# A change to a kernel

A Trainium2 kernel in raw Bass. Each change is traced through the code before it is run; then its result is given, and at the end why.

## The inputs

From the reference program:

~~~python
D_MODEL = 1024
BATCH = 1
SEQ = 512
DEPTH = 1
CHUNK = 64
N_META = 16
DN_HEADS = 8
DN_DK = 128
DN_DV = 256
DN_CONV = 4
DN_QK = DN_HEADS * DN_DK
DN_V = DN_HEADS * DN_DV
SB_HEADS = 8
SB_DH = 128
SB_W = SB_HEADS * SB_DH
SB_BLOCK = 128
D_FF = -(-8 * D_MODEL // (3 * 256)) * 256
PROJ_WIDTH = 2 * DN_QK + 2 * DN_V + 2 * DN_HEADS + 3 * SB_W + 2 * D_MODEL
RMS_EPS = 1e-6
L2_EPS = 1e-6
DEPTH_2 = 2
N_MIXERS = 3
GRID_W = 64
EPS = 1e-6
N_HEADS = 16
HEAD_DIM = D_MODEL // N_HEADS
N_KV_HEADS = 4
Q_BLOCK = 128
ROPE_THETA = 10000.0
HY_ORDER = 2
HY_EMB_DIM = 33
HY_FILTER_WIDTH = 64
HY_FAST_DECAY = 0.3
HY_SLOW_DECAY = 1.5
HY_TARGET = 1e-2
S5_GROUP = 16
S5_GROUPS = D_MODEL // S5_GROUP
S5_STATE = 64
S5_DT_MIN = 1e-3
S5_DT_MAX = 1e-1
D_FF_2 = 2816
_drawn_inputs = setup_inputs
def setup_inputs(seed=0):
    out = dict(first_inputs(seed))
    for name, value in second_inputs(seed + 1).items():
        if name != "x":
            out[name + "_2"] = value
    return out
def setup_inputs(seed=0):
    import zlib
    import numpy as np
    out = dict(_drawn_inputs(seed))
    spreads = {}
    factors = {'norm_mix_gain': 3.544,
     'dn_out_norm_gain': 7.885,
     'sb_q_norm_gain': 8.0,
     'sb_k_norm_gain': 8.0,
     'norm_ffn_gain': 3.778,
     'norm1_g_2': 5.568,
     'norm2_g_2': 8.0,
     'final_g_2': 2.96,
     'attn_q_gain_2': 8.0,
     'attn_k_gain_2': 8.0,
     'hy_conv_b_2': 5.709,
     'hy_f_b1_2': 4.761,
     'hy_f_b2_2': 3.686,
     'hy_f_freq_2': 8.0,
     'ffn_conv_b_2': 8.0}
    for name, (base, spread) in spreads.items():
        noise = np.random.default_rng([zlib.crc32(name.encode()), seed]).standard_normal(out[name].shape)
        drawn = base * np.exp(spread * noise) if base else spread * noise
        out[name] = __import__('jax').numpy.asarray(drawn.astype(out[name].dtype))
    for name, factor in factors.items():
        out[name] = (out[name] * factor).astype(out[name].dtype)
    return out
~~~

## The kernel

This version passes the check below. Parts that the changes do not touch are left out, as marked.

~~~python
from contextlib import ExitStack
import numpy as np
import concourse.bass as bass
from concourse import mybir
F32 = mybir.dt.float32
F32R = mybir.dt.float32r
ALU = mybir.AluOpType
ACT = mybir.ActivationFunctionType
AX = mybir.AxisListType
ds = bass.ds
P = 128
D = 1024
KD = D // P
SEQ = 512
# ... lines 15 to 17 left out
NT = SEQ // P
# ... lines 19 to 52 left out
def tables():
# ... lines 54 to 84 left out
    by_parity = np.concatenate([t[0::2], t[1::2]])
# ... lines 86 to 98 left out
def build(nc, A, out, stop=None):
    ctx = ExitStack()
    with ctx:
# ... lines 102 to 128 left out
        ident, triu, tril, pair_ones, vis_neg, dup0, dup1, rot = (square[:, n * P:(n + 1) * P] for n in range(8))
# ... lines 130 to 140 left out
        def cols(name, n, count):
# ... lines 142 to 182 left out
        S = fresh("S", HEADS, DV)
# ... lines 184 to 190 left out
        for g in range(2):
            group.append(dict(
# ... lines 193 to 200 left out
                sm=fresh(f"sm{g}", 8, G4)))
# ... lines 202 to 250 left out
        U = fresh("U", 3 * KD, SEQ)
        ZL = at("ZL", [KD, SEQ], work, dtype=F32R)
        ZH = at("ZH", [KD, SEQ], work + KD * SEQ, dtype=F32R)
        UP_AT = here[0]
        UP = fresh("UP", 2, SEQ + 2)
        PM = fresh("PM", 2, NT, SEQ)
        XZ = fresh("XZ", 4, SEQ)
        AS = fresh("AS", SEQ)
        YT = at("YT", [2, SEQ], UP_AT)
# ... lines 260 to 271 left out
        YF = fresh("YF", 2, 4, SEQ)
        ZK = fresh("ZK", NT, SEQ)
# ... lines 274 to 276 left out
        KP = fresh("KP", 2, 4, SEQ)
        YB = fresh("YB", 4, SEQ)
        assert here[0] <= hn_at - KD * T
        OUT = at("OUT", [NT, D], work)
        ps = ctx.enter_context(nc.psum_tensor("ps", [P, 8, 512], F32))
# ... lines 282 to 321 left out
        y_conv, y_f, y_ab, y_pm, y_n, y_rn = sem("y_conv"), sem("y_f"), sem("y_ab"), sem("y_pm"), sem("y_n"), sem("y_rn")
        y_t, y_tc, y_k, y_kc, y_kp = sem("y_t"), sem("y_tc"), sem("y_k"), sem("y_kc"), sem("y_kp")
        y_dft, y_zc, y_x, y_cb, y_y, y_inv, y_z = sem("y_dft"), sem("y_zc"), sem("y_x"), sem("y_cb"), sem("y_y"), sem("y_inv"), sem("y_z")
# ... lines 325 to 327 left out
        class Gemm:
# ... lines 329 to 361 left out
            def buf(self, t):
                return (self.f0 + t) % 2
# ... lines 364 to 403 left out
        def pe_tile(pe, gm, i, r, m, x, wide_t=False, ready=None):
            t = 2 * r + m
            b = gm.buf(t)
# ... lines 407 to 443 left out
        hy_out = Gemm(w_cols(A["hy_w_out_2"][0], 0), 4, KD)
# ... lines 445 to 447 left out
        def taken(eng, gm, i, t):
            eng.wait_ge(acc_free[gm.buf(t)], i * (gm.turn // 2) + gm.freed(t))
        def acc_in(eng, gm, i, t):
            eng.wait_ge(acc_ready, i * (2 * R) + gm.ready(t))
            return gm.buf(t)
# ... lines 453 to 492 left out
        def norm_add(dve, u, k):
# ... lines 494 to 496 left out
            dve.tensor_tensor(x, x, ps[:, 1 + k % 2 * 2, :], ALU.add).then_inc(n_add, 1)
        def norm_dve(dve, u, x, gain, n, shift=None):
            hi_all, lo_all, y_all = normed(n)
            def lo(k):
                dve.wait_ge(n_hi, KD * u + k + 1)
                y = y_all[:, k, :]
                if shift:
                    ins = dve.scalar_tensor_tensor(lo_all[:, k, :], y, shift(k), hi_all[:, k, :], ALU.add, ALU.subtract)
                else:
                    ins = dve.tensor_tensor(lo_all[:, k, :], y, hi_all[:, k, :], ALU.subtract)
# ... lines 507 to 532 left out
        def pe_gemm_pair(pe, gm, x, ready=None, after=None):
# ... lines 534 to 537 left out
            for i, slabs in turns:
                for u, r, m in gm.units(len(slabs)):
                    t, q = u // 2, u % 2
                    b = gm.buf(t)
# ... lines 542 to 556 left out
        def pool_split(pool, gm):
            for i, slabs in turns_of(gm):
                seen = set()
                for u, r, m in gm.units(len(slabs)):
                    if r not in seen:
                        pool.wait_ge(slot_full[gm.slot(r)], i * (16 * gm.parts * R // 2) + gm.full(r))
                        seen.add(r)
                    w, hi, lo = gm.view(r)[:, :, m * P:(m + 1) * P], gm.half(u, 0), gm.half(u, 1)
                    first, second = slice(0, gm.mid), slice(gm.mid, gm.kt)
# ... lines 566 to 569 left out
                    pool.tensor_tensor(lo[:, first, :], w[:, first, :], hi[:, first, :], ALU.subtract).then_inc(split_first, 1)
# ... lines 571 to 573 left out
                    pool.tensor_tensor(lo[:, second, :], w[:, second, :], hi[:, second, :], ALU.subtract).then_inc(split_ready, 1)
        def split_tile(eng, x, hi, lo):
            eng.tensor_copy(hi, x)
            eng.drain()
            return eng.tensor_tensor(lo, x, hi, ALU.subtract)
# ... lines 579 to 581 left out
                return ps[:, b, 0:n]
            c -= SEQ
            return ps[:, b + 1 + c // 416, c % 416:c % 416 + n]
        def sb_cols(x, t):
            return x[:, SB_AT[t]:SB_AT[t] + SEQ - SB_Q[t]]
# ... lines 587 to 593 stand in the diff
        one = lambda ap: ap.rearrange("(j k) -> j k", j=1)
        POOL_SMALL, ACT_SMALL = 16, 16
        def load_rows(eng, done, name, src, twice=False):
            r, n = ROWS[name]
            w = src.shape[-1]
            eng.dma_start(prow[r % P:r % P + n, r // P, 0:w], src).then_inc(done, 16)
            if twice:
                eng.dma_start(prow[r % P:r % P + n, r // P, w:2 * w], src).then_inc(done, 16)
# ... lines 602 to 622 left out
        def ada_dve(dve, i, c):
# ... lines 624 to 626 left out
            for h in range(2):
# ... lines 628 to 631 left out
                else:
# ... lines 633 to 635 left out
                    ins = dve.scalar_tensor_tensor(ads[:, j % 2, :] if k == KD - 1 else acc, w, scale, acc, ALU.mult, ALU.add)
# ... lines 637 to 646 left out
        def _(sp):
# ... lines 648 to 650 left out
            done = []
            for gm in plan:
# ... lines 653 to 669 left out
                if gm is hy_out:
# ... lines 671 to 674 left out
                    sp.wait_ge(y_dft, 2 * UNITS)
                done += [gm.last(r) for r in range(gm.nslab)]
                turns, rest = gm.nslab // R, gm.nslab % R
                for r in range(min(R, gm.nslab)):
                    if gm.s0 + r >= 2:
                        sp.wait_ge(split_ready, done[gm.s0 + r - 2])
                    if gm is hy_out and r == 1:
                        sp.wait_ge(y_inv, UNITS * NT)
# ... lines 683 to 698 left out
        def _(pool):
# ... lines 700 to 725 left out
            pool.tensor_tensor(wabl[:, :, :], wab[:, :, :], wabh[:, :, :], ALU.subtract).then_inc(wab_split, 1)
# ... lines 727 to 767 left out
            def filter_in(u):
                half_d = slice(u % 2 * SEQ, (u % 2 + 1) * SEQ)
# ... lines 770 to 772 left out
            def k_parts(u, f):
                pool.wait_ge(y_kc, 2 * u + f + 1)
                if u:
                    pool.wait_ge(y_cb, 4 * (u - 1) + 2 * f + 2)
                ce, co, se, so = (KS[:, n, :] for n in range(4))
                pool.tensor_tensor(KP[:, f, 0, :], ce, co, ALU.add)
# ... lines 779 to 794 stand in the diff
            filter_in(1)
            k_parts(0, 0)
            k_parts(0, 1)
            y_parts(0, 0)
            pool.wait_ge(y_pm, 2 * NT)
            filter_in(2)
            for u in range(UNITS):
                if u:
# ... lines 803 to 811 stand in the diff
            for gm in (hy_out, fc_in[1], fc_out[1]):
                pool_split(pool, gm)
        @block.tensor
        def _(pe):
# ... lines 816 to 823 left out
            for k in range(KD):
                if k >= 2:
                    pe.wait_ge(t_done, 2 * (k - 1))
                for n in range(NT):
                    mm = pe.transpose(ps[:, k % 2, n * P:(n + 1) * P], xt[:, n, k * P:(k + 1) * P], ident)
                mm.then_inc(t_ready, 1)
                pe.transpose(ps[:, 2 + k % 2, 0:META], mt[:, k * P:(k + 1) * P], ident[0:META, 0:META])\
# ... lines 831 to 834 left out
            for n in range(PT):
                mm = pe.transpose(ps[:, 4 + n // 4, n % 4 * P:(n % 4 + 1) * P], prow[:, n, :], ident)
# ... lines 837 to 851 left out
            for n in range(NT + 1):
                m, c0 = (P, META + n * P) if n < NT else (META, 0)
                pe.transpose(ps[0:m, 6, n * 16:(n + 1) * 16], abT[:, c0:c0 + m], ident[0:16, 0:16])
            pe.matmul(ps[:, 7, 0:16], ones[0:1, :], abrow[:, :], start=True, stop=True).then_inc(ab_ready, 1)
            def v_turn(i, t):
# ... lines 857 to 860 left out
                for c in range(NT):
                    mm = pe.transpose(ps[:, 6, c * P:(c + 1) * P], src[:, META + c * P:META + (c + 1) * P], ident)
                mm.then_inc(vt_ready, 1)
                pe.transpose(ps[0:META, 7, 0:P], src[:, 0:META], ident).then_inc(vt_ready, 1)
# ... lines 865 to 889 left out
            for h in range(HEADS):
                mm = pe.transpose(ps[0:m, 3 + h // 4, h % 4 * P:(h % 4 + 1) * P], KC[:, h, 0:m], ident)
            mm.then_inc(m_pe, 1)
            for l in range(4):
                pe.wait_ge(m_dve, 4 + 3 * l)
                for h in range(HEADS):
                    mm = pe.matmul(ps[0:m, 0, h * m:(h + 1) * m], mlm[:, h, :], my[:, h, :] if l else ident[0:m, 0:m],
# ... lines 897 to 915 left out
            with pe.Fori(0, NT) as c:
# ... lines 917 to 933 left out
                for l in range(LEVELS):
                    for g in range(2):
# ... lines 936 to 941 left out
                        for h in range(G4):
                            mm = pe.matmul(ps[:, b, h * P:(h + 1) * P], G["lm"][:, l % 2, h, :],
                                           G["y"][:, h, :] if l else ident, start=True, stop=True)
                        mm.then_inc(E["prod"], 1)
                        if l == 0:
                            for h in range(G4):
                                mm = pe.transpose(ps[:, b + 1, h * P:(h + 1) * P], G["k"][:, h, :], ident)
# ... lines 949 to 1018 left out
            def sv_turn(t):
# ... lines 1020 to 1023 left out
                pe.transpose(ps[:, 7, 0:P], NSQ[:, t % 2, T - P:T], ident).then_inc(sv_t, 1)
# ... lines 1025 to 1109 left out
            def q_part(n, bank, ks):
                gm, t, _ = GQ_TILES[n]
                if ks[0] == 0:
                    pe.wait_ge(split_first, gm.u0 + t + 1)
                    if n < AHEAD:
                        pe.wait_ge(acc_free[gm.buf(t)], gm.free(t))
                    else:
                        pe.wait_ge(a_done, n)
                for k in ks:
# ... lines 1119 to 1123 left out
                if ks[-1] == KD - 1:
                    mm.then_inc(acc_ready, 1)
            def v_turn_over(t):
                taken(pe, gq_v, 0, t)
                for c in range(NT):
                    mm = pe.transpose(ps[:, 4 + t, c * P:(c + 1) * P], PTB[:, 0, 0, t, c * P:(c + 1) * P], ident)
                mm.then_inc(sv_t, 1)
            def scores(e):
# ... lines 1132 to 1136 left out
                for s in range(2):
                    x = slice(s * HD, (s + 1) * HD)
                    mm = pe.matmul(ps[:, e % 2 * 2 + s, :], QG[x, p, q * P:(q + 1) * P], KDUP[x, p // 2, :], start=True, stop=True)
                mm.then_inc(a_s, 1)
            def turn_over(e):
                for s in range(2):
# ... lines 1143 to 1146 left out
                    for kt in range(NT):
                        mm = pe.transpose(ps[:, 4 + s, kt * P:(kt + 1) * P], PB[:, e % 2, s, kt * P:(kt + 1) * P], ident)
                    mm.then_inc(a_t, 1)
            def weighted(p):
# ... lines 1151 to 1153 left out
                for kt in range(NT):
                    for s in range(2):
                        x = slice(s * HD, (s + 1) * HD)
# ... lines 1157 to 1169 left out
            q_part(2, 2 * gq_q.buf(0), range(KD))
            k_dup(1)
            k_dup(2)
            q_part(3, 2 * gq_q.buf(1), range(4))
            qk_sum(2)
            k_dup(3)
            q_part(3, 2 * gq_q.buf(1), range(4, KD))
# ... lines 1177 to 1210 left out
            even_odd = lambda x, n: x.rearrange("p (h i e) -> p e h i", e=2, h=2)[:, n // 2, n % 2, :]
            def filter_tile(u, t, b):
                if t == 0:
                    pe.wait_ge(y_am, 1)
                    pe.wait_ge(y_w, 48 * (u + 1))
                for s in range(2):
                    mm = pe.matmul(ps[:, b + s, :], even_odd(A1[:, 1 - s, :], t), W3[:, :], start=True, stop=True)
                mm.then_inc(y_f, 1)
# ... lines 1219 to 1223 left out
            for i, slabs in turns_of(hy_in):
                for r in slabs:
                    for m in range(2):
# ... lines 1227 to 1231 left out
                        if n + 1 in FILTER_AT:
# ... lines 1233 to 1235 left out
                            filter_tile(0, t, 4 + t % 2 * 2)
                        if n == FILTER_FROM + 2 * NT:
                            filter_norm(0, 6)
            def turn_in(u):
                if u < 2:
                    pe.wait_ge(y_conv, (u + 1) * NT)
                else:
                    pe.wait_ge(y_z, (u - 1) * NT)
# ... lines 1244 to 1253 stand in the diff
                    pe.wait_ge(y_kc, 2 * u + 1)
                else:
                    pe.wait_ge(y_pm, (u + 1) * NT)
                    if u >= 2:
                        pe.wait_ge(y_rn, u + 1)
                        pe.wait_ge(y_z, (u - 1) * NT)
                fs = slice(f * P, (f + 1) * P)
# ... lines 1261 to 1265 left out
            def z_transform(u, f, norm=None):
                if f:
                    pe.wait_ge(y_x, 2 * u + 1)
                else:
                    pe.wait_ge(y_tc, (u + 1) * NT)
                    if u in (1, 2):
                        pe.wait_ge(y_pm, (u + 2) * NT)
                fs = slice(f * P, (f + 1) * P)
                for s in range(2):
                    for t in range(NT):
                        mm = pe.matmul(ps[:, 4 + s * 2 + t // 2, :], t_fwd[:, s, t, fs], ZK[:, t, :],
                                       start=t % 2 == 0, stop=t % 2 == 1)
                    if s == 0 and norm:
                        filter_norm(norm, 2)
                mm.then_inc(y_dft, 1)
            def filters(u):
# ... lines 1282 to 1292 stand in the diff
                                   start=f + s == 0, stop=f + s == 2)
                return mm
            def inverse(u):
                pe.wait_ge(y_y, 2 * u + 2)
                if u + 2 < UNITS:
                    pe.wait_ge(y_pm, (u + 2) * NT + 1)
                else:
                    pe.wait_ge(y_kc, 2 * UNITS)
                for c in range(NT):
                    if c >= 2 and u + 2 < UNITS:
                        pe.wait_ge(y_z, u * NT + c - 1)
                    for e in range(2):
                        for f in range(2):
# ... lines 1306 to 1314 stand in the diff
            z_transform(0, 0)
            k_transform(0, 1)
            pe.wait_ge(y_kc, 2)
            filter_tile(1, 0, 0)
            filter_tile(1, 1, 2)
            z_transform(0, 1)
            pe.wait_ge(y_pm, NT + 1)
            filter_tile(1, 2, 0)
            pe.wait_ge(y_pm, NT + 2)
            filter_tile(1, 3, 2)
            for u in range(UNITS - 1):
                if u:
                    z_transform(u, 0, u + 1)
                k_transform(u + 1, 0)
                if u:
                    z_transform(u, 1)
                k_transform(u + 1, 1)
# ... lines 1332 to 1337 stand in the diff
                else:
                    z_transform(u + 1, 0)
# ... lines 1340 to 1354 stand in the diff
            norm_pe(pe, 6)
            for n in range(NT):
                for h in range(2):
                    pe.wait_ge(n_out, 6 * KD + (KD if n else 4 * (h + 1)))
                    if n >= 1:
                        pe.wait_ge(f_out, 2 * n + h - 1)
                    for k in range(4):
                        mm = pe.transpose(ps[:, 4 + h, k * P:(k + 1) * P], HS[:, 4 * h + k, n * P:(n + 1) * P], ident)
                    mm.then_inc(f_t, 1)
        @block.scalar
        def _(act):
# ... lines 1366 to 1378 left out
            for part in range(2):
                for name, src in (("gq", A["attn_q_gain_2"]), ("gk", A["attn_k_gain_2"])):
                    r = ROWS[name][0]
                    act.dma_start(prow[r % P:r % P + 1, r // P, part * HD:(part + 1) * HD], src).then_inc(act_small_in, 16)
# ... lines 1383 to 1391 left out
            def conv_in(gm, i, t):
                b = acc_in(act, gm, i, t)
                act.activation(split(xpad[:, t % 2, 3:3 + T]), half(2 * b), ACT.Copy).then_inc(acc_free[b], 1)
# ... lines 1395 to 1401 left out
            act.activation(split(abT[:, :]), half(4, 16), ACT.Copy).then_inc(ab_l, 1)
# ... lines 1403 to 1428 left out
            with act.Fori(0, NT) as c:
# ... lines 1430 to 1437 left out
                for g in range(2):
                    G, E, b = group[g], chunk[g], 4 * g
                    act.activation(G["dt"][:, :, :], G["dt"][:, :, :], ACT.Exp, bias=zero, scale=1.0)
                    act.activation(G["sm"][:, 2:4, :], G["sm"][:, 0:2, :], ACT.Exp, bias=zero, scale=1.0).then_inc(E["expd"], 1)
                for l in range(1, LEVELS):
                    for g in range(2):
                        G, E, b = group[g], chunk[g], 4 * g
                        act.wait_ge(E["prod"], c * LEVELS + l + 1)
                        act.activation(G["lp"][:, 1, :, :], ps[:, b, :].rearrange("p (h n) -> p h n", h=G4), ACT.Copy)\
                            .then_inc(E["pcopy"], 1)
                for g in range(2):
                    G, E, b = group[g], chunk[g], 4 * g
                    act.wait_ge(E["wt"], c + 1)
                    act.activation(G["x"][:, :, :], ps[:, b, :].rearrange("p (h n) -> p h n", h=G4), ACT.Copy, scale=-1.0)\
                        .then_inc(E["nw"], 1)
                for g in range(2):
                    G, E, b = group[g], chunk[g], 4 * g
                    act.wait_ge(E["vn"], c + 1)
                    act.activation(G["lp"][:, :, :, :].rearrange("p a h n -> p a (h n)"), ps[:, b + 2:b + 4, :], ACT.Copy)\
                        .then_inc(E["vnc"], 1)
                for g in range(2):
                    G, E, b = group[g], chunk[g], 4 * g
                    act.wait_ge(E["o"], c + 1)
                    act.activation(VO[:, ds(c, 1), g * G4:(g + 1) * G4, :].rearrange("p c h n -> p (c h n)"),
                                   ps[:, b:b + 2, :].rearrange("p a n -> p (a n)"), ACT.Copy).then_inc(E["oc"], 1)
# ... lines 1463 to 1491 left out
            for i, slabs in groups(act, sb_qk):
                for t in range(2 * R):
# ... lines 1494 to 1497 left out
                    act.activation(split(QSK[:, ds(n, 1), :].rearrange("p a n -> p (a n)")), half(2 * b), ACT.Copy)\
# ... lines 1499 to 1502 left out
            def sb_evac(n):
# ... lines 1504 to 1507 left out
                act.activation(z[:, 0:SEQ], ps[:, 0, :], ACT.Copy, scale=s)
                act.activation(z[:, SEQ:SBW].rearrange("p (a n) -> p a n", a=2), ps[:, 1:3, 0:416], ACT.Copy, scale=s)\
# ... lines 1510 to 1515 left out
            def sb_weights(n):
                for h, x in enumerate((sbz[:, n % 3, 0:SEQ], sbz[:, n % 3, SEQ:SBW])):
                    act.wait_ge(sb_lw, 2 * n + h + 1)
                    act.activation(x, x, ACT.Exp, bias=zero, scale=1.0).then_inc(sb_w, 1)
            def sb_out(n):
                act.wait_ge(sb_o, n + 1)
                act.activation(QSK[:, n, 0:SEQ], ps[:, 6 + n % 2, :], ACT.Copy).then_inc(sb_oc, 1)
            for t in range(KD):
# ... lines 1524 to 1526 left out
                act.activation(split(NSQ[:, t % 2, :]), half(2 * b), ACT.Copy).then_inc(acc_free[b], 1)
# ... lines 1528 to 1538 left out
            act.activation(csil[:, :], cols("c", 0, KD), ACT.Silu).then_inc(silu_c, 1)
# ... lines 1540 to 1547 left out
            def hi_of(gm, n, i, r):
                taken(act, gm, i, 2 * r + 1)
                act.activation(AFH[:, i * R + r, :], ps[:, 1 + r % 2 * 2, :], ACT.Copy).then_inc(f_hi, 1)
# ... lines 1551 to 1560 left out
            def q_in(n):
# ... lines 1562 to 1566 left out
                act.activation(QG[:, place, :], x, ACT.Copy).then_inc(acc_free[b], 1)
# ... lines 1568 to 1573 left out
            def k_both(g):
                act.wait_ge(a_dup, g + 1)
                act.activation(KDUP[:, g, :], ps[:, 4 + g % 2, :], ACT.Copy).then_inc(a_dupc, 1)
            def v_in(t):
                b = acc_in(act, gq_v, 0, t)
                act.activation(PTB[:, 0, 0, t, :], ps[:, 2 * b, :], ACT.Copy).then_inc(acc_free[b], 1)
# ... lines 1580 to 1586 left out
            def turned(e):
# ... lines 1588 to 1590 left out
                for s in range(2):
                    act.wait_ge(a_t, 2 * e + s + 1)
                    act.activation(PTB[:, p % 2, s, :, q * P:(q + 1) * P], ps[:, 4 + s, :].rearrange("p (k n) -> p k n", k=NT), ACT.Copy)\
                        .then_inc(a_tc, 1)
            def heads_hi(p):
                act.wait_ge(a_o, p + 1)
                act.activation(OGH[:, p, :], ps[:, 6, :], ACT.Copy).then_inc(a_oc, 1)
# ... lines 1598 to 1625 left out
            def act_conv_ffn(l, u):
                norm_act(act, u, lambda k: H[:, k, META:T], SEQ, shift_of(l, 1), tile=residual((gq_out, hy_out)[l]))
# ... lines 1628 to 1646 left out
            for i, slabs in turns_of(hy_in):
                for t in range(2 * R):
# ... lines 1649 to 1652 left out
                    act.activation(UP[:, t % 2, 1:SEQ + 1], ps[:, 2 * b, :], ACT.Copy).then_inc(acc_free[b], 1)
                    if n == FILTER_FROM - 3:
                        sin_of(1)
                    if n - 1 in FILTER_AT:
                        filter_abs(0, FILTER_AT[n - 1])
# ... lines 1658 to 1664 stand in the diff
                    act.wait_ge(y_kp, 2 * u + f)
                act.activation(KS[:, :, :], ps[:, 0:4, :], ACT.Copy).then_inc(y_kc, 1)
            def z_even(u, f):
                act.wait_ge(y_dft, 2 * u + f + 1)
                if u or f:
                    act.wait_ge(y_cb, 4 * u + 2 * f)
                act.activation(XZ[:, 0:2, :], ps[:, 4:8:2, :], ACT.Copy).then_inc(y_zc, 1)
            def skipped(u, c):
# ... lines 1673 to 1677 left out
                act.activation(ytmp[:, c % 2, :], U[:, n, :], ACT.Copy, scale=col("skip", u // 2 * KD + n)).then_inc(y_sk, 1)
            def z_hi(u, c):
                n = u % 2 * NT + c
                act.wait_ge(y_z, u * NT + c + 1)
                act.activation(ZH[:, n, :], U[:, n, :], ACT.Copy).then_inc(y_hi, 1)
# ... lines 1683 to 1690 left out
            for u in range(UNITS):
                if 0 < u < UNITS - 1:
                    z_even(u, 0)
                if u + 1 < UNITS:
# ... lines 1695 to 1699 left out
                if u + 1 < UNITS:
                    k_out(u + 1, 1)
                    turned_in(u + 1)
                if u + 2 == UNITS:
# ... lines 1704 to 1706 left out
                if u + 2 < UNITS:
# ... lines 1708 to 1727 left out
        def _(dve):
# ... lines 1729 to 1745 left out
            def conv(gm, i, t, taps):
# ... lines 1747 to 1749 left out
                for j in range(1, 4):
                    dve.drain()
                    ins = dve.scalar_tensor_tensor(y, x[:, j:j + T], taps(j), y, ALU.mult, ALU.add)
# ... lines 1753 to 1762 left out
            dve.tensor_tensor(soft[:, 0, :, 0:8], soft[:, 0, :, 0:8], heads_of(ab[:, 8:16], NT + 1), ALU.add)
# ... lines 1764 to 1767 left out
            dve.scalar_tensor_tensor(soft[:, 0, :, 0:8], soft[:, 0, :, 0:8], 0.0, soft[:, 1, :, 0:8], ALU.max, ALU.add)
# ... lines 1769 to 1798 left out
            dve.tensor_tensor(ml[:, :, :], wide(msm[:, 0, :], m), h16(0), ALU.subtract)
            dve.tensor_tensor(msm[:, 1, :], h16(0)[:, :, m - 1], msm[:, 0, :], ALU.subtract).then_inc(m_dve, 1)
            dve.drain()
            dve.tensor_tensor(ml[:, :, :], ml[:, :, :], heads_of(masks[0:m, 1, 0:m], HEADS), ALU.add).then_inc(m_dve, 1)
# ... lines 1803 to 1807 left out
            for l in range(4):
# ... lines 1809 to 1811 left out
                if l == 0:
                    idn = heads_of(ident[0:m, 0:m], HEADS)
                    dve.tensor_tensor(mx[:, :, :], idn, mlm[:, :, :], ALU.subtract).then_inc(m_dve, 1)
                    dve.tensor_tensor(my[:, :, :], idn, h16(0), ALU.subtract).then_inc(m_dve, 1)
                else:
                    dve.tensor_copy(mp[:, :, :], h16(0)).then_inc(m_dve, 1)
                    dve.wait_ge(m_pe, 2 * l + 2)
                    dve.tensor_tensor(my[:, :, :], my[:, :, :], h16(1), ALU.subtract)
                    dve.tensor_tensor(mx[:, :, :], mx[:, :, :], h16(2), ALU.subtract).then_inc(m_dve, 1)
# ... lines 1821 to 1832 left out
            def stage_decay(c, g):
                G, E, hs = group[g], chunk[g], slice(g * G4, (g + 1) * G4)
                dve.tensor_copy(G["sm"][:, 6, :], b_tok[:, ds(c, 1), hs].rearrange("p c h -> p (c h)"))
                dve.tensor_copy(G["sm"][:, 7, :], g_tok[:, ds(c, 1), hs].rearrange("p c h -> p (c h)"))
                dve.drain()
                dve.tensor_copy(G["gb"][:, :, :], wide(G["sm"][:, 7, :])).then_inc(E["staged"], 1)
            def stage_k(c, g):
                hs = slice(g * G4, (g + 1) * G4)
                dve.tensor_copy(group[g]["k"][:, :, :], KC[:, hs, ds(c * P + META, P)]).then_inc(chunk[g]["staged"], 1)
            def chunk_dve(c, more):
                for g in range(2):
                    G, E, b = group[g], chunk[g], 4 * g
                    dve.wait_ge(E["gates"], c * 2 + 1)
                    dve.tensor_copy(G["sm"][:, 0, :], ps[:, b + 1, 0:G4])
                    dve.drain()
                    dve.tensor_tensor(G["dt"][:, :, :], heads4(b), wide(G["sm"][:, 0, :]), ALU.subtract)
                    dve.tensor_tensor(G["sm"][:, 1, :], heads4(b)[:, :, P - 1], G["sm"][:, 0, :], ALU.subtract)
# ... lines 1850 to 1866 left out
                    dve.tensor_tensor(G["sm"][:, 4, :], G["sm"][:, 6, :], G["sm"][:, 2, :], ALU.mult)
                    dve.scalar_tensor_tensor(G["q"][:, :, :], QC[:, hs, ds(c * P + META, P)], q_scale, G["x"][:, :, :], ALU.mult, ALU.mult)
                    dve.tensor_copy(G["sm"][:, 5, :], G["x"][:, :, P - 1])
                dve.drain()
                idn = heads_of(ident, G4)
                for g in range(2):
# ... lines 1873 to 1876 left out
                    dve.tensor_tensor(G["y"][:, :, :], idn, heads4(b), ALU.subtract).then_inc(E["inv"], 1)
                for g in range(2):
# ... lines 1879 to 1881 left out
                    dve.tensor_tensor(G["k"][:, :, :], heads4(b + 1), wide(G["sm"][:, 3, :]), ALU.mult).then_inc(E["kbg"], 1)
                for l in range(1, LEVELS):
                    for g in range(2):
                        G, E, b = group[g], chunk[g], 4 * g
                        dve.wait_ge(E["delta"], c * (2 * LEVELS - 3) + (2 * l - 1))
                        dve.tensor_tensor(G["y"][:, :, :], G["y"][:, :, :], heads4(b + 2), ALU.subtract).then_inc(E["inv"], 1)
                    for g in range(2 if l < LEVELS - 1 else 0):
                        G, E, b = group[g], chunk[g], 4 * g
                        dve.wait_ge(E["delta"], c * (2 * LEVELS - 3) + 2 * l)
                        dve.tensor_tensor(G["x"][:, :, :], G["x"][:, :, :], heads4(b + 3), ALU.subtract).then_inc(E["inv"], 1)
                for g in range(2):
# ... lines 1893 to 1895 left out
                    dve.tensor_tensor(vb, vsrc, wide(G["sm"][:, 6, :], DV), ALU.mult).then_inc(E["vb"], 1)
# ... lines 1897 to 1907 left out
                        ins = dve.scalar_tensor_tensor(Sh, Sh, G["sm"][:, 5, h:h + 1],
                                                       ps[:, b + 2 + h // 2, h % 2 * DV:(h % 2 + 1) * DV], ALU.mult, ALU.add)
# ... lines 1910 to 1946 left out
            def sb_soft(n):
# ... lines 1948 to 1950 left out
                dve.scalar_tensor_tensor(sbn[:, :], sbz[:, n % 3, :], 0.0, sbe[:, :], ALU.max, ALU.add).then_inc(sb_n, 1)
            def sb_log_w(n):
                z = sbz[:, n % 3, :]
                dve.wait_ge(sb_c, 2 * n + 1)
                dve.tensor_tensor(z[:, 0:SEQ], z[:, 0:SEQ], ps[:, 3, :], ALU.subtract).then_inc(sb_lw, 1)
                rest = z[:, SEQ:SBW].rearrange("p (a n) -> p a n", a=2)
                dve.wait_ge(sb_c, 2 * n + 2)
                dve.tensor_tensor(rest, rest, ps[:, 4:6, 0:416], ALU.subtract).then_inc(sb_lw, 1)
# ... lines 1959 to 1997 left out
            def add_residual(gm, u, gate=None, before=None):
                for t in range(KD):
# ... lines 2000 to 2005 left out
                    if gate is None:
                        dve.tensor_tensor(x, x, ps[:, 2 * b, :], ALU.add).then_inc(acc_free[b], 1)
                    else:
                        dve.scalar_tensor_tensor(x, ps[:, 2 * b, :], gate(t), x, ALU.mult, ALU.add).then_inc(acc_free[b], 1)
# ... lines 2010 to 2013 left out
            def gate_up(gm, n, i, r):
# ... lines 2015 to 2018 left out
                dve.tensor_tensor(AFL[:, j, :], prod, AFH[:, j, :], ALU.subtract).then_inc(f_split, 1)
# ... lines 2020 to 2027 left out
            dve.tensor_tensor(mod[:, :, :].rearrange("p l n -> p (l n)"), ps[:, 4, 0:ADA], cols("ada_b", 0, ADA), ALU.add)
            dve.drain()
            for l in range(2):
                for n, name in enumerate(("norm1", "norm2")):
                    c = (n * 3 + 1) * KD
                    ins = dve.scalar_tensor_tensor(gsc[:, l, n, :], mod[:, l, c:c + KD], 1.0, cols(name, l * KD, KD), ALU.add, ALU.mult)
# ... lines 2034 to 2043 left out
            def rope(n):
# ... lines 2045 to 2049 left out
                dve.tensor_tensor(x, x, rtmp[:, :], ALU.add).then_inc(a_done, 1)
# ... lines 2051 to 2065 left out
            def heads_lo(p):
                dve.wait_ge(a_oc, p + 1)
                dve.tensor_tensor(OGL[:, p, :], ps[:, 6, :], OGH[:, p, :], ALU.subtract).then_inc(split_x, 1)
# ... lines 2069 to 2093 left out
            def dve_conv_ffn(l, u):
                shift_dve(dve, u, l, 1)
                for i, slabs in turns_of(fc_in[l]):
                    for r in slabs:
# ... lines 2098 to 2100 left out
                        dve.tensor_scalar(y, x, dcol(f"fc_w{l}", j + KF), dcol(f"fc_b{l}", j), ALU.mult, ALU.add)
                        dve.drain()
                        dve.scalar_tensor_tensor(y[:, 1:SEQ], x[:, 0:SEQ - 1], dcol(f"fc_w{l}", j), y[:, 1:SEQ], ALU.mult, ALU.add)
                        dve.drain()
                        dve.scalar_tensor_tensor(y[:, 0:SEQ - 1], x[:, 1:SEQ], dcol(f"fc_w{l}", j + 2 * KF), y[:, 0:SEQ - 1],
                                                 ALU.mult, ALU.add).then_inc(acc_free[b], 1)
# ... lines 2107 to 2119 left out
            def sin_arg(n):
# ... lines 2121 to 2123 left out
                dve.tensor_scalar(x, ps[0:m, 7 - n, :], col(("b1", "b2")[n])[0:m], col("freq")[0:m], ALU.add, ALU.mult)
                dve.drain()
                dve.tensor_scalar(k, x, 1.0 / (2.0 * np.pi), rounder, ALU.mult, ALU.add)
                dve.drain()
                dve.tensor_scalar(k, k, rounder, None, ALU.subtract)
                dve.drain()
                dve.scalar_tensor_tensor(x, k, -two_pi_hi, x, ALU.mult, ALU.add)
                dve.drain()
                dve.scalar_tensor_tensor(x, k, -two_pi_lo, x, ALU.mult, ALU.add)
# ... lines 2133 to 2135 left out
            def hyena_conv(i, t):
                n = i * (2 * R) + t
                taken(dve, hy_in, i, t)
                x, y = UP[:, t % 2, :], U[:, n, :]
                dve.tensor_scalar(y, x[:, 0:SEQ], dcol("hy_w", n), dcol("hy_b", n), ALU.mult, ALU.add)
                dve.drain()
                dve.scalar_tensor_tensor(y, x[:, 1:SEQ + 1], dcol("hy_w", n + 3 * KD), y, ALU.mult, ALU.add)
                dve.drain()
                dve.scalar_tensor_tensor(y, x[:, 2:SEQ + 2], dcol("hy_w", n + 6 * KD), y, ALU.mult, ALU.add).then_inc(y_conv, 1)
# ... lines 2145 to 2158 left out
            def filter_sum(u, t):
# ... lines 2160 to 2165 left out
                else:
                    dve.tensor_tensor(x, x, y, ALU.max)
                    dve.drain()
                    dve.tensor_tensor(AS[:, :], AS[:, :], x, ALU.add).then_inc(y_n, 1)
                dve.drain()
            def norm_out(u, b):
                dve.wait_ge(y_f, u * (NT + 1) + NT + 1)
                dve.reciprocal(rn[:, u % 2, :], ps[:, b, 0:NT]).then_inc(y_rn, 1)
            for i, slabs in turns_of(hy_in):
                for t in range(2 * R):
# ... lines 2176 to 2179 left out
                    if n == FILTER_FROM - 2:
                        second_copy()
                    if n in FILTER_AT:
                        filter_out(0, FILTER_AT[n], 4 + FILTER_AT[n] % 2 * 2)
                    if n - 1 in FILTER_AT:
# ... lines 2185 to 2213 stand in the diff
                dve.wait_ge(y_hi, (u - 2) * NT + c + 1)
                dve.tensor_tensor(ZL[:, n, :], U[:, n, :], ZH[:, n, :], ALU.subtract).then_inc(split_x, 1)
            def gated(u, parts):
                for c in range(NT):
                    n = u % 2 * NT + c
                    z, y = U[:, n, :], ytmp[:, c % 2, :]
                    dve.wait_ge(y_sk, u * NT + c + 1)
                    dve.wait_ge(y_inv, u * NT + c + 1)
                    for x, dst in parts(c, pairs(y)):
                        dve.scalar_tensor_tensor(dst, x, rn[:, u % 2, c:c + 1], dst, ALU.mult, ALU.add)
                    dve.drain()
                    dve.tensor_tensor(z, y, U[:, KD + u // 2 * KD + n, :], ALU.mult).then_inc(y_z, 1)
                    if u + 2 < UNITS:
                        filter_sum(u + 2, c)
                    elif c:
                        z_lo(u, c - 1)
# ... lines 2230 to 2236 stand in the diff
            filter_sum(1, 0)
            filter_sum(1, 1)
            filter_out(1, 2, 0)
            filter_out(1, 3, 2)
            multiply(0, 1)
# ... lines 2242 to 2254 stand in the diff
            multiply(2, 0)
# ... lines 2256 to 2262 stand in the diff
            dve.wait_ge(n_rs, 7)
            for k in range(KD):
                dve.scalar_tensor_tensor(HS[:, k, :], H[:, k, META:T], col("final", k), NRS[:, 0:SEQ], ALU.mult, ALU.mult)\
                    .then_inc(n_out, 1)
            for n in range(NT):
# ... lines 2268 to 2285 left out
~~~

## The check

Each version is built for the chip and then run in the instruction-level simulator with its race detector on. The run must end, and the outputs must be finite and agree with the reference within bounds. A version can fail by a data race, a semaphore race, a deadlock, NaN or inf, wrong values, a read of memory that it has not written, or a refusal by the build. The simulator fills memory that was never written with NaN and refuses most reads of bytes that still belong to an earlier tile. The race detector takes semaphore waits and drains, with what follows from them, as order. Queue order serves between TensorE's matmuls and transposes, except in the row-tile case below; on another engine it does not order a compute instruction's write after an earlier compute instruction's read, whatever the distance. It also counts as data races, when nothing orders them, two engines on one PSUM bank and 32-partition quadrant, reads included; two matmuls from different row tiles of one tiling mode into one bank and quadrant; and two Pool instructions in which different Q7 cores both read or both write the same 16 partitions, the cores being counted from each operand's start partition. A wait on an engine's compute instruction covers its earlier compute instructions. Most reads of SBUF or PSUM bytes last written under another tensor's name are refused, padding included.

## Change 1, to the kernel above

~~~diff
--- before.py
+++ after.py
@@ -587,7 +587,8 @@
         FILTER_FROM = 13
         FILTER_AT = {FILTER_FROM + 2 * t: t for t in range(NT)}
         UNITS = 2 * ORDERS
-        LAST_ODD = [2 * hy_out.buf(0), 2 * hy_out.buf(1), 1, 3]
+        LAST_EVEN = [2 * hy_out.buf(0), 2 * hy_out.buf(1), 1, 3]
+        HALVES = (slice(0, SEQ // 2), slice(SEQ // 2, SEQ))
         def y_step(c, l, x=0):
             return c * (2 * LEVELS - 2) + ((2 * l if l else 1) + x)
         tile = lambda ap: ap.rearrange("j (k p) -> (j k) p", p=P)
@@ -779,16 +780,16 @@
                 pool.tensor_tensor(KP[:, f, 1, :], se, so, ALU.add)
                 pool.tensor_tensor(KP[:, f, 2, :], ce, co, ALU.subtract)
                 pool.tensor_tensor(KP[:, f, 3, :], so, se, ALU.subtract).then_inc(y_kp, 1)
-            def y_parts(u, f):
+            def y_parts(u, f, x=slice(0, SEQ), done=0):
                 if u:
                     pool.wait_ge(y_inv, u * NT)
-                c, si, cm, sm = (YB[:, n, :] for n in range(4))
-                pool.wait_ge(y_cb, 4 * u + 2 * f + 1)
-                pool.tensor_tensor(YF[:, f, 0, :], c, cm, ALU.add)
-                pool.tensor_tensor(YF[:, f, 2, :], c, cm, ALU.subtract)
-                pool.wait_ge(y_cb, 4 * u + 2 * f + 2)
-                pool.tensor_tensor(YF[:, f, 1, :], si, sm, ALU.subtract)
-                pool.tensor_tensor(YF[:, f, 3, :], si, sm, ALU.add).then_inc(y_y, 1)
+                c, si, cm, sm = (YB[:, n, x] for n in range(4))
+                pool.wait_ge(y_cb, 4 * u + 2 * f + 1 + done)
+                pool.tensor_tensor(YF[:, f, 0, x], c, cm, ALU.add)
+                pool.tensor_tensor(YF[:, f, 2, x], c, cm, ALU.subtract)
+                pool.wait_ge(y_cb, 4 * u + 2 * f + 2 + done)
+                pool.tensor_tensor(YF[:, f, 1, x], si, sm, ALU.subtract)
+                pool.tensor_tensor(YF[:, f, 3, x], si, sm, ALU.add).then_inc(y_y, 1)
             filter_in(0)
             pool_split(pool, hy_in)
             pool.wait_ge(y_pm, NT)
@@ -803,9 +804,12 @@
                     y_parts(u, 0)
                 if u + 1 < UNITS:
                     k_parts(u + 1, 0)
-                y_parts(u, 1)
                 if u + 1 < UNITS:
+                    y_parts(u, 1)
                     k_parts(u + 1, 1)
+                else:
+                    for n, x in enumerate(HALVES):
+                        y_parts(u, 1, x, 2 * n)
                 if u + 3 < UNITS:
                     pool.wait_ge(y_pm, (u + 3) * NT)
                     filter_in(u + 3)
@@ -1244,10 +1248,8 @@
                 if u:
                     pe.wait_ge(y_x, 2 * u)
                 for t in range(NT):
-                    if t >= 2:
-                        pe.wait_ge(y_tc, u * NT + t - 1)
                     for c in range(NT):
-                        mm = pe.transpose(ps[:, 4 + t % 2, c * P:(c + 1) * P], even_odd(U[:, u % 2 * NT + c, :], t), ident)
+                        mm = pe.transpose(ps[:, 4 + t, c * P:(c + 1) * P], even_odd(U[:, u % 2 * NT + c, :], t), ident)
                     mm.then_inc(y_t, 1)
             def k_transform(u, f):
                 if f:
@@ -1282,11 +1284,9 @@
                 pe.wait_ge(y_kc, 2 * u)
                 filter_tile(u, 0, 0)
                 filter_tile(u, 1, 2)
-                if u == 2:
-                    pe.wait_ge(y_rn, 2)
-                filter_tile(u, 2, 6)
                 pe.wait_ge(y_tc, u * NT)
-                filter_tile(u, 3, 4)
+                filter_tile(u, 2, 4)
+                filter_tile(u, 3, 6)
             def y_products(dst, c, e, f):
                 for s in range(2):
                     mm = pe.matmul(dst, YF[:, f, e * 2 + s, c * P:(c + 1) * P], t_inv[:, s, f, e * SEQ // 2:(e + 1) * SEQ // 2],
@@ -1306,9 +1306,9 @@
                             mm = y_products(ps[:, c % 2 if u + 2 < UNITS else c, e * SEQ // 2:(e + 1) * SEQ // 2], c, e, f)
                     mm.then_inc(y_inv, 1)
             pe.wait_ge(y_pm, NT)
+            pe.wait_ge(y_rn, 1)
             turn_in(0)
             pe.wait_ge(table_full, 32)
-            pe.wait_ge(y_rn, 1)
             taken(pe, hy_in, 2, 2 * R - 1)
             taken(pe, hy_in, 2, 2 * R - 2)
             k_transform(0, 0)
@@ -1332,6 +1332,7 @@
                 if u == 0:
                     pe.wait_ge(y_x, 2)
                     filter_norm(1, 6)
+                    pe.wait_ge(y_rn, 2)
                 turn_in(u + 1)
                 if u + 2 < UNITS:
                     filters(u + 2)
@@ -1340,15 +1341,18 @@
                 inverse(u)
             u = UNITS - 1
             z_transform(u, 1)
-            pe.wait_ge(y_x, 2 * UNITS)
             pe.wait_ge(y_z, u * NT)
-            for f in range(2):
-                pe.wait_ge(y_y, 2 * u + f + 1)
+            pe.wait_ge(y_y, 2 * u + 1)
+            for e in range(2):
+                if e:
+                    pe.wait_ge(y_x, 2 * UNITS + 1)
                 for c in range(NT):
-                    for e in range(2):
-                        mm = y_products(ps[:, (4 + c, LAST_ODD[c])[e], 0:SEQ // 2], c, e, f)
-                    if f:
-                        mm.then_inc(y_inv, 1)
+                    y_products(ps[:, (LAST_EVEN[c], 4 + c)[e], 0:SEQ // 2], c, e, 0)
+            for c in range(NT):
+                pe.wait_ge(y_y, 2 * u + 2 + c // 2)
+                for e in range(2):
+                    mm = y_products(ps[:, (LAST_EVEN[c], 4 + c)[e], 0:SEQ // 2], c, e, 1)
+                mm.then_inc(y_inv, 1)
             pe.wait_ge(y_z, u * NT + 1)
             pe_gemm(pe, hy_out, lambda k: (ZH[:, k, :], ZL[:, k, :]), lambda k: (split_x, NT + 2 * KD + k + 1))
             pe_conv_ffn(1, 5)
@@ -1658,7 +1662,7 @@
             def turned_in(u):
                 for t in range(NT):
                     act.wait_ge(y_t, u * NT + t + 1)
-                    act.activation(ZK[:, t, :], ps[:, 4 + t % 2, :], ACT.Copy).then_inc(y_tc, 1)
+                    act.activation(ZK[:, t, :], ps[:, 4 + t, :], ACT.Copy).then_inc(y_tc, 1)
             def k_out(u, f):
                 act.wait_ge(y_k, 2 * u + f + 1)
                 if u or f:
@@ -2185,29 +2189,31 @@
                         filter_sum(0, FILTER_AT[n - 1])
                     if n == FILTER_FROM + 2 * NT:
                         norm_out(0, 6)
-            def multiply(u, f):
+            def multiply(u, f, cols=(slice(0, SEQ),)):
                 dve.wait_ge(y_zc, 2 * u + f + 1)
                 dve.drain()
-                dve.tensor_tensor(XZ[:, 2, :], XZ[:, 0, :], ps[:, 5, :], ALU.subtract)
-                dve.tensor_tensor(XZ[:, 3, :], ps[:, 7, :], XZ[:, 1, :], ALU.subtract)
-                dve.drain()
-                dve.tensor_tensor(XZ[:, 0, :], XZ[:, 0, :], ps[:, 5, :], ALU.add)
-                dve.tensor_tensor(XZ[:, 1, :], XZ[:, 1, :], ps[:, 7, :], ALU.add).then_inc(y_x, 1)
+                for x in cols:
+                    dve.tensor_tensor(XZ[:, 2, x], XZ[:, 0, x], ps[:, 5, x], ALU.subtract)
+                    dve.tensor_tensor(XZ[:, 3, x], ps[:, 7, x], XZ[:, 1, x], ALU.subtract)
+                    dve.drain()
+                    dve.tensor_tensor(XZ[:, 0, x], XZ[:, 0, x], ps[:, 5, x], ALU.add)
+                    dve.tensor_tensor(XZ[:, 1, x], XZ[:, 1, x], ps[:, 7, x], ALU.add).then_inc(y_x, 1)
                 dve.drain()
                 dve.wait_ge(y_kp, 2 * u + f + 1)
                 if u or f:
                     dve.wait_ge(y_y, 2 * u + f)
-                zc, zs, zcm, zsm = (XZ[:, n, :] for n in range(4))
-                kc, ks, kcm, ksm = (KP[:, f, n, :] for n in range(4))
-                for part, (a, b, am, bm), op in ((0, (kc, ks, kcm, ksm), ALU.subtract), (1, (ks, kc, ksm, kcm), ALU.add)):
-                    dve.tensor_tensor(YB[:, part, :], zc, a, ALU.mult)
-                    dve.tensor_tensor(YT[:, 0, :], zs, b, ALU.mult)
-                    dve.tensor_tensor(YB[:, 2 + part, :], zcm, am, ALU.mult)
-                    dve.tensor_tensor(YT[:, 1, :], zsm, bm, ALU.mult)
-                    dve.drain()
-                    dve.tensor_tensor(YB[:, part, :], YB[:, part, :], YT[:, 0, :], op)
-                    dve.tensor_tensor(YB[:, 2 + part, :], YB[:, 2 + part, :], YT[:, 1, :], op).then_inc(y_cb, 1)
-                    dve.drain()
+                for x in cols:
+                    zc, zs, zcm, zsm = (XZ[:, n, x] for n in range(4))
+                    kc, ks, kcm, ksm = (KP[:, f, n, x] for n in range(4))
+                    for part, (a, b, am, bm), op in ((0, (kc, ks, kcm, ksm), ALU.subtract), (1, (ks, kc, ksm, kcm), ALU.add)):
+                        dve.tensor_tensor(YB[:, part, x], zc, a, ALU.mult)
+                        dve.tensor_tensor(YT[:, 0, x], zs, b, ALU.mult)
+                        dve.tensor_tensor(YB[:, 2 + part, x], zcm, am, ALU.mult)
+                        dve.tensor_tensor(YT[:, 1, x], zsm, bm, ALU.mult)
+                        dve.drain()
+                        dve.tensor_tensor(YB[:, part, x], YB[:, part, x], YT[:, 0, x], op)
+                        dve.tensor_tensor(YB[:, 2 + part, x], YB[:, 2 + part, x], YT[:, 1, x], op).then_inc(y_cb, 1)
+                        dve.drain()
             pairs = lambda x: x.rearrange("p (t e) -> p t e", e=2)
             def z_lo(u, c):
                 n = u % 2 * NT + c
@@ -2230,7 +2236,7 @@
                 if u + 2 >= UNITS:
                     z_lo(u, NT - 1)
             whole = lambda b, y: [(split(ps[:, b, :]).rearrange("p e t -> p t e"), y)]
-            by_parity = lambda c, y: [(ps[:, (4 + c, LAST_ODD[c])[e], 0:SEQ // 2], y[:, :, e]) for e in range(2)]
+            by_parity = lambda c, y: [(ps[:, (LAST_EVEN[c], 4 + c)[e], 0:SEQ // 2], y[:, :, e]) for e in range(2)]
             multiply(0, 0)
             filter_out(1, 0, 0)
             filter_out(1, 1, 2)
@@ -2242,13 +2248,13 @@
             filter_sum(1, 2)
             filter_sum(1, 3)
             norm_out(1, 6)
-            for t, b in enumerate((0, 2, 6, 4)):
+            for t, b in enumerate((0, 2, 4, 6)):
                 filter_out(2, t, b)
             gated(0, lambda c, y: whole(c % 2, y))
             norm_out(2, 2)
             multiply(1, 0)
             multiply(1, 1)
-            for t, b in enumerate((0, 2, 6, 4)):
+            for t, b in enumerate((0, 2, 4, 6)):
                 filter_out(3, t, b)
             gated(1, lambda c, y: whole(c % 2, y))
             norm_out(3, 2)
@@ -2256,7 +2262,7 @@
             multiply(2, 1)
             multiply(3, 0)
             gated(2, whole)
-            multiply(3, 1)
+            multiply(3, 1, HALVES)
             gated(3, by_parity)
             add_residual(hy_out, 5, lambda t: mod[:, 1, 2 * KD + t:2 * KD + t + 1])
             dve_conv_ffn(1, 5)
~~~

### Trace

Step 1. The hunks in order.
- `LAST_ODD` becomes `LAST_EVEN`, with the same list. `HALVES` is two 256-column slices.
- Pool `y_parts` gains `x` and `done`: YB, YF, y_cb, y_y.
- Pool loop: at u=3 `y_parts(3,1)` runs twice, once per half.
- PE `turn_in`: banks `4 + t` instead of `4 + t % 2`. The y_tc wait is gone.
- `filters`: tiles 2 and 3 go to banks 4 and 6 after y_tc. The y_rn wait is gone.
- `y_rn, 1` moves before `turn_in(0)`, and `y_rn, 2` before `turn_in(1)`.
- Last inverse: banks swapped between e=0 and e=1, y_x wait is 9, y_y waits are 7, 8, 9.
- ACT `turned_in`: bank `4 + t`.
- DVE `multiply`: `cols` loops over XZ, YB, YT, y_x, y_cb.
- DVE `by_parity`, the bank tuples (0,2,4,6), and `multiply(3, 1, HALVES)`.

Step 2. y_cb counts. `inverse(0..2)` plus the tail, and y_sem formulas such as `2 * UNITS` against calls `multiply(0,0)` to `multiply(3,1)`, give UNITS = 4. Seven whole multiplies give y_cb = 14. `multiply(3,1,HALVES)` increments at half 0 part 0 (15), half 0 part 1 (16), half 1 part 0 (17), half 1 part 1 (18). Pool waits `4*3 + 2*1 + 1 + 0` = 15, then 16, and with done=2, 17 and 18. At 15 YB parts 0 and 2 of columns 0:256 are final, which are exactly c and cm; at 16 si and sm. The second half matches in the same way.

Step 3. Can DVE overwrite YB under Pool? Half 1 is written while Pool reads half 0: disjoint columns. The earlier reader is `y_parts(3,0)`; `dve.wait_ge(y_y, 2 * u + f)` = 7 covers it. y_y is 6 after u=2, 7 after `y_parts(3,0)`, then 8 and 9. Closed.

Step 4. DVE hazards inside the split multiply. In the first loop, XZ[2,x] reads XZ[0,x]; a drain stands before XZ[0,x] is rewritten. The second half touches other columns. A drain follows the loop before zc, zs, zcm, zsm are read. In the second loop YT[0,x] is read by the combining op, and `dve.drain()` stands before the next part writes it. All operands are SBUF, or one PSUM input, as before. `cols` as a parameter hides the outer `cols(name, n, count)`, but the body never calls that function.

Step 5. y_x counts. Seven multiplies give 7, and the last gives 8 and 9. Waits by PE: `z_transform(3,1)` waits 7; `turn_in(3)` waits 6; the tail waits `2 * UNITS + 1` = 9. So no printed wait below 9 wrongly expects the whole of the last multiply.

Step 6. Tail, e=0, f=0. PE writes LAST_EVEN banks, a permutation of {0,2} plus 1 and 3. Who last used banks 0-3? `k_transform(3,1)` and its reader `k_out`, then `inverse(2)`, which waits `y_kc, 2 * UNITS` and writes banks c = 0..3. `gated(2, whole)` reads them, and `pe.wait_ge(y_z, u * NT)` = 12 still precedes. DVE may be reading banks 5 and 7 in `multiply(3,1)` meanwhile, and ACT 4 and 6: other banks. No conflict.

Step 7. Tail, e=1, f=0. Banks 4-7. DVE reads 5 and 7 until y_x = 9, and PE waits 9. ACT's read of 4 and 6 increments y_zc, on which the multiply waited, so 9 covers that too. That wait comes before the first write to bank 4.

Step 8. f=1 loop. c=0 and 1 use YF columns 0:256 and wait y_y 8; c=2 and 3 use 256:512 and wait 9. YF[:,0] is covered by 7. Each of the eight banks holds one group: `start=f + s == 0` once, in the f=0 pass, and no other start lands in that bank before stop. The PSUM page of the Trainium skill says a first_mm clears the bits of the whole bank; here no other open group shares a bank.

Step 9. y_inv rises 13 to 16 for c=0..3. `gated(3)` waits 12+c+1 and reads (LAST_EVEN[c], 4+c) for e=0,1, the tuple PE wrote. While DVE reads c's pair, PE writes c+1's pair. Parity: e selects `y[:, :, e]` and YF parts 2e, 2e+1, unchanged by the swap. Values agree.

Step 10. Does `hy_out` take its banks too early? `pe.wait_ge(y_z, 13)` covers c=0, whose non-4+c bank is still 2*buf(0). The k=7 operand of tile 0 waits split_x, produced after all four gated steps, before tile 1 can write. The per-c bank set is the same as before, so the swap changes nothing here.

Step 11. Deadlock in the tail? PE waits y_y 7, which needs y_cb 14 and y_inv 12, both produced before. y_x 9 needs y_zc 8, from y_dft 8, which `z_transform(3,1)` gave already. y_y 8 and 9 need the multiply only. No loop back to PE.

Step 12. `turn_in(0)` now writes 4-7 without waits. Filter tiles of unit 0 used 4-7; `pe.wait_ge(y_pm, NT)` precedes. The norm in bank 6 is read by `norm_out(0, 6)`, and y_rn 1 now precedes. The body of `filter_out` is left out; its y_pm increment is taken as the release, as every printed bank reuse treats it. Does moving y_rn block? `norm_out(0,6)` stands in DVE's hy_in loop at n=21, before anything that needs the turns.

Step 13. `turn_in(1)`. Banks 4-7 held `z_transform(0,1)`; y_x 2 covers DVE and ACT. `filter_norm(1, 6)` writes bank 6, read by `norm_out(1, 6)`, and y_rn 2 now precedes. Could that hang? DVE runs filter_sum(1,2), (1,3), then norm_out directly. The norm product consumes AS after those sums, so PE already depends on them before the new wait. The interior of `filter_norm` is left out. Nothing printed between depends on a turn.

Step 14. `turn_in(2)` and `turn_in(3)`: y_x 4 and 6 cover banks 4-7 from `z_transform(1,1)` and `(2,1)`; the norms there are in bank 2. ACT reads bank 4+t after y_t u*4+t+1, while PE is in a later bank or past it.

Step 15. What follows each turn? `filters(2)` waits y_tc 8 before banks 4-7; `filters(3)` waits 12; `z_transform(3,0)` waits 16; `z_transform(0,0)` waits 4. So the removed in-turn waits leave every bank released. DVE reads tiles 2 and 3 from (4, 6), matching PE. Next writers `z_transform(1,0)` and `(2,0)` wait y_pm 12 and 16. `inverse` uses banks 0 and 1 with y_pm 9 and 13, and tile 0 is still in bank 0.

Step 16. Weighing. No fault is found. The riskiest new access is the e=0 pass into banks 0-3 while `multiply(3,1)` is under way; `pe.wait_ge(y_z, u * NT)` closes it, and `y_x, 2 * UNITS + 1` closes banks 4-7. What remains is some unseen wait on y_x or y_y in the omitted lines. The forecast is that the run passes.

Verdict before the run: it passes the check (chance of passing: 92 in 100).

### Result

The version passed the check. It also gave the right result on a Trainium2 chip.

## Why change 1 passed

A near version failed with a data race:

~~~text
PsumBankConflict: PSUM bank conflict (core 0): PE WRITE(ps) and the earlier DVE READ(ps) both use PSUM bank 6, partitions 0-31, and nothing orders them: the earlier instruction is DVE instruction #1505 and engine PE is only synchronized with DVE instructions through #1501.
Prior Instruction I-19237 : DVE Reciprocal wait:S[y_f]>=5 out=[dt.float32@rn_159_set:[[8, 128], [1, 4]]] in=[dt.float32@ps_set+3072:[[4096, 128], [1, 4]]]  update:S[y_rn]++1
[cut]
~~~

From that version to this one:

~~~diff
--- before.py
+++ after.py
@@ -1307,7 +1307,7 @@
                     mm.then_inc(y_inv, 1)
             pe.wait_ge(y_pm, NT)
+            pe.wait_ge(y_rn, 1)
             turn_in(0)
             pe.wait_ge(table_full, 32)
-            pe.wait_ge(y_rn, 1)
             taken(pe, hy_in, 2, 2 * R - 1)
             taken(pe, hy_in, 2, 2 * R - 2)
~~~

The change lets `turn_in` write `ps[:, 4 + t, ...]`, so for unit 0 it now reaches bank 6 at t=2; with `4 + t % 2` it touched only banks 4 and 5. Bank 6 also holds the result of `filter_norm(0, 6)`, which DVE reads in `norm_out(0, 6)`: `dve.reciprocal(rn[:, u % 2, :], ps[:, b, 0:NT]).then_inc(y_rn, 1)`. The waits on `y_pm` do not cover that later read. `pe.wait_ge(y_rn, 1)`, now placed before `turn_in(0)`, does.

The near version keeps that wait after `turn_in(0)`. Its message names the pair's DVE side: a Reciprocal on `ps_set+3072`, waiting `y_f>=5` and incrementing `y_rn`, against a PE write to bank 6 with DVE known only through #1501 while the read is #1505. `y_f` 5 is `NT + 1` at u=0, so this is `norm_out(0, 6)`. The PE write is not identified by name; the differing lines make it likely the t=2 transposes of `turn_in(0)`.

The rule is the check's, in the message: two engines on one bank and quadrant need an order. The PSUM page of the Trainium skill says the same of the chip, where such a collision raises an error. The matching read in bank 6 for unit 1 is covered by `pe.wait_ge(y_rn, 2)` before `turn_in(1)`.

The trace in hindsight. The forecast was right. Step 12 decided it: it names `norm_out(0, 6)` as the bank 6 reader and the moved `y_rn` wait as its cover, and step 13 does this for unit 1. Step 16 ranked the tail as riskiest, whereas the near run broke at the unit 0 turn. The `y_z` 13 of step 10 recounts, and so do the y_inv, y_y and y_cb values of steps 2, 3, 8, 9 and 11. Step 12 is loose where it says "without waits": only the `y_tc` waits inside the turn are gone, and `turn_in(0)` still waits `y_conv` 4, which does not release bank 6. Steps 12 and 13 rested on left-out bodies of `filter_out` and `filter_norm`, and step 16 left open unseen waits on `y_x` or `y_y`; the pass settles these for the simulator, and the chip's right result shows no failure there.

To carry over. When a PE loop is spread from two PSUM banks to four, list the last reader of each newly used bank, small statistic reads included, and check that the wait on that reader stands before the first write, not merely later in the same stream.
